# A change to a kernel

A Trainium2 kernel in raw Bass. Each change is traced through the code before it is run; then its result is given, and at the end why.

## The inputs

From the reference program:

~~~python
D_MODEL = 1024
BATCH = 1
SEQ = 256
DEPTH = 1
DEC_BATCH = 8
DEC_SEQ = 16
PAST_LEN = 128
CHUNK = 64
D_RNN = D_MODEL
N_LRU_BLOCKS = 16
LRU_BLOCK = D_RNN // N_LRU_BLOCKS
CONV_WIDTH = 4
LRU_C = 8.0
MLP_CHUNK = 128
N_MLP_GROUPS = 4
MLP_GROUP_DIM = D_MODEL // 8
D_MLP = N_MLP_GROUPS * MLP_GROUP_DIM
SPLITS = (D_RNN, 2 * D_RNN, 2 * D_RNN + D_MLP, 2 * D_RNN + 2 * D_MLP, 2 * D_RNN + 2 * D_MLP + D_MODEL)
N_IN = 2 * D_RNN + 2 * D_MLP + 2 * D_MODEL
N_EXPERTS = 32
TOP_K = 4
D_EXPERT = D_MODEL
SWIGLU_LIMIT = 7.0
SWIGLU_ALPHA = 1.702
MOE_BLOCK = 128
RMS_EPS = 1e-6
LN_EPS = 1e-5
kernel_name = "hawk_gmlp_moe_streaming_step"
_drawn_inputs = setup_inputs
def setup_inputs(seed: int = 0) -> dict:
    key = jax.random.key(seed)
    ks = iter(jax.random.split(key, 40))
    def nrm(shape, scale):
        return jax.random.normal(next(ks), shape, jnp.float32) * scale
    u_a = jax.random.uniform(next(ks), (DEPTH, D_RNN), jnp.float32, minval=0.9, maxval=0.999)
    return {
        "x_prompt": nrm((BATCH, SEQ, D_MODEL), 1.0),
        "x_sample": nrm((DEC_BATCH, DEC_SEQ, D_MODEL), 1.0),
        "state_conv": nrm((DEPTH, DEC_BATCH, CONV_WIDTH - 1, D_RNN), 1.0),
        "state_h": nrm((DEPTH, DEC_BATCH, D_RNN), 0.5),
        "norm1_g": 1.0 + nrm((DEPTH, D_MODEL), 0.02),
        "w_in": nrm((DEPTH, D_MODEL, N_IN), D_MODEL ** -0.5),
        "conv_w": nrm((DEPTH, CONV_WIDTH, D_RNN), CONV_WIDTH ** -0.5),
        "conv_b": nrm((DEPTH, D_RNN), 0.01),
        "w_rg": nrm((DEPTH, N_LRU_BLOCKS, LRU_BLOCK, LRU_BLOCK), LRU_BLOCK ** -0.5),
        "b_rg": nrm((DEPTH, D_RNN), 0.01),
        "w_ig": nrm((DEPTH, N_LRU_BLOCKS, LRU_BLOCK, LRU_BLOCK), LRU_BLOCK ** -0.5),
        "b_ig": nrm((DEPTH, D_RNN), 0.01),
        "lru_lambda": jnp.log(u_a) - jnp.log1p(-u_a),
        "ln_v_g": 1.0 + nrm((DEPTH, D_MLP), 0.02),
        "ln_v_b": nrm((DEPTH, D_MLP), 0.01),
        "w_s": nrm((DEPTH, N_MLP_GROUPS, MLP_CHUNK, MLP_CHUNK), MLP_CHUNK ** -0.5),
        "b_s": 1.0 + nrm((DEPTH, N_MLP_GROUPS, MLP_CHUNK), 0.1),
        "w_proj_a": nrm((DEPTH, D_RNN, D_MODEL), D_RNN ** -0.5),
        "w_proj_b": nrm((DEPTH, D_MLP, D_MODEL), D_MLP ** -0.5),
        "w_out": nrm((DEPTH, D_MODEL, D_MODEL), D_MODEL ** -0.5),
        "norm2_g": 1.0 + nrm((DEPTH, D_MODEL), 0.02),
        "w_router": nrm((DEPTH, D_MODEL, N_EXPERTS), D_MODEL ** -0.5),
        "b_router": nrm((DEPTH, N_EXPERTS), 0.01),
        "w_gate_up": nrm((DEPTH, N_EXPERTS, D_MODEL, 2 * D_EXPERT), D_MODEL ** -0.5),
        "b_gate_up": nrm((DEPTH, N_EXPERTS, 2 * D_EXPERT), 0.01),
        "w_down": nrm((DEPTH, N_EXPERTS, D_EXPERT, D_MODEL), D_EXPERT ** -0.5),
        "b_down": nrm((DEPTH, N_EXPERTS, D_MODEL), 0.01),
        "final_norm_g": 1.0 + nrm((D_MODEL,), 0.02),
    }
def setup_inputs(seed=0):
    import zlib
    import numpy as np
    out = dict(_drawn_inputs(seed))
    spreads = {}
    factors = {'b_rg': 23.801,
     'b_ig': 15.854,
     'ln_v_g': 2.831,
     'ln_v_b': 4.607,
     'b_gate_up': 8.0,
     'b_down': 8.0,
     'final_norm_g': 9.685}
    for name, (base, spread) in spreads.items():
        noise = np.random.default_rng([zlib.crc32(name.encode()), seed]).standard_normal(out[name].shape)
        drawn = base * np.exp(spread * noise) if base else spread * noise
        out[name] = __import__('jax').numpy.asarray(drawn.astype(out[name].dtype))
    for name, factor in factors.items():
        out[name] = (out[name] * factor).astype(out[name].dtype)
    return out
~~~

## The kernel

This version passes the check below. Parts that the changes do not touch are left out, as marked.

~~~python
from contextlib import ExitStack
import concourse.bass as bass
from concourse import mybir
ALU = mybir.AluOpType
ACT = mybir.ActivationFunctionType
F32 = mybir.dt.float32
F32R = mybir.dt.float32r
BF16 = mybir.dt.bfloat16
I32 = mybir.dt.int32
U32 = mybir.dt.uint32
AX_X = mybir.AxisListType.X
P = 128
D = 1024
CB = D // P
# ... lines 15 to 23 left out
NE = 32
TOPK = 4
LIMIT, ALPHA = 7.0, 1.702
RMS_EPS, LN_EPS = 1e-6, 1e-5
KB = 4
UC = 512
# ... lines 30 to 36 stand in the diff
Z_U = 2
PB_U = Z_U + 2 * NZ
# ... lines 39 to 45 stand in the diff
UNITS = ([((0, 1), PAIR)] + [(r, PAIR) for r in PAIR_RANKS[0:3]] + [((WIDE_RANK, NARROW_RANK), WIDE), (SOLO_RANKS[0:1], SOLO)]
         + [(r, PAIR) for r in PAIR_RANKS[3:7]] + [(SOLO_RANKS[1:2], SOLO)] + [(r, PAIR) for r in PAIR_RANKS[7:13]])
NU = len(UNITS)
LAST = NU - 1
LOADS = [EXP_U * sum(len(r) for r, _ in UNITS[:i_]) for i_ in range(NU + 1)]
OVER_STEP = 2 * SLOTS
OVER_SLOTS = tuple((LOADS[LAST] + m_) % RINGS for m_ in range(EXP_U))
OVER_ROWS = 5
OVER_GROUP = 8
OVER_GROUPS = -(-(T * TOPK // (SLOTS + 1)) // OVER_GROUP)
OVER_N = OVER_GROUP * OVER_GROUPS + 1
COMBINE_BANKS = (4, 6, 4)
def strips(shape):
    w = NE if shape is WIDE else SLOTS
    owner = [x for width, x in shape for _ in range(width // w)]
    return [(w * i, w, x) for i, x in enumerate(owner)]
# ... lines 62 to 67 left out
def hawk_gmlp_moe_streaming_step(
    nc, x_prompt, x_sample, state_conv, state_h, norm1_g, w_in, conv_w, conv_b, w_rg, b_rg, w_ig, b_ig,
    lru_lambda, ln_v_g, ln_v_b, w_s, b_s, w_proj_a, w_proj_b, w_out, norm2_g, w_router, b_router,
    w_gate_up, b_gate_up, w_down, b_down, final_norm_g,
    y_prompt, y_sample, new_conv_prompt, new_h_prompt, new_conv_sample, new_h_sample, new_v_sample,
):
    base = (nc.sbuf_base + 31) // 32 * 32
    with ExitStack() as ctx:
        def at(name, offset, shape, dt=F32):
            return nc.alloc_sbuf_tensor_at(name, shape, dt, offset=base + offset)
        def sem(name):
            return ctx.enter_context(nc.semaphore(name))
# ... lines 80 to 86 stand in the diff
        lru_a = at("lru_a", 81920, [P, CB // 2, T])
        wst = at("wst", 88064, [P, 2, MG, P])
        lng = at("lng", 92160, [P, DM])
        lnb = at("lnb", 79872, [P, DM])
        bsb = at("bsb", 71680, [P, MG, P])
        tmp = at("tmp", 94208, [P, CB // 2, T])
        state_out = at("state_out", 102400, [36, D])
        act_h = at("act_h", 102400, [P, CB, T], F32R)
        act_l = at("act_l", 114688, [P, CB, T], F32R)
        xt = at("xt", 102400, [P, CB, P])
        g1 = at("g1", 106496, [P, 2, UC])
        u1 = at("u1", 110592, [P, 2, UC])
        out_h = at("out_h", 106496, [P, D], F32R)
        out_l = at("out_l", 110592, [P, D], F32R)
# ... lines 101 to 106 left out
        xs = at("xs", 151552, [P, TT, D])
        bias_hl = at("bias_hl", 114688, [2 * NE, 2 * D], F32R)
        bdn = at("bdn", 184320, [3 * NE, D])
        bdn_hl = at("bdn_hl", 122880, [3 * NE, D], F32R)
        gate_b = at("gate_b", 163840, [P, CB, T])
        ws_raw = at("ws_raw", 163840, [P, 2, MG, P])
        state_in = at("state_in", 172032, [32, D])
# ... lines 114 to 126 left out
        ranked = at("ranked", 110592, [1, NE, NE])
# ... lines 128 to 130 left out
        bias_raw = at("bias_raw", 176128, [2 * NE, 2 * D])
# ... lines 132 to 134 left out
        y = at("y", 189440, [P, TT, D])
        lruw = at("lruw", 201728, [P, 2, CB, P])
        fnb = at("fnb", 205824, [P, D])
# ... lines 138 to 142 left out
        small = at("small", 211488, [P, 320])
# ... lines 144 to 147 left out
        h0 = small[:, 0:64].rearrange("p (c b) -> p c b", b=ST)
        st8 = small[:, 64:128]
# ... lines 150 to 174 left out
        over_v = at("over_v", 188416, [1, 3 * NE])
        xn2 = at("xn2", 126976, [P, TT, D])
        squares = at("squares", 201728, [P, D])
        squares3 = at("squares3", 126976, [P, 2, UC])
        lam8 = small[:, 128:152]
        bn = small[:, 152:170].rearrange("p (t k) -> p t k", k=6)
# ... lines 181 to 191 stand in the diff
        const_ready, pool_step, dve_step = sem("const_ready"), sem("pool_step"), sem("dve_step")
        zeroed = sem("zeroed")
        squared, rstd_in, rstd_out, xs_ready = sem("squared"), sem("rstd_in"), sem("rstd_out"), sem("xs_ready")
        rows_turned, rows_copied, xs_turned, xn_high, xn_ready = (
            sem("rows_turned"), sem("rows_copied"), sem("xs_turned"), sem("xn_high"), sem("xn_ready"))
        lam_in, lam_exp, lam_ln_in, lam_ln, lam_ready = (
            sem("lam_in"), sem("lam_exp"), sem("lam_ln_in"), sem("lam_ln"), sem("lam_ready"))
        z_ready, z_evac, conv_done = sem("z_ready"), sem("z_evac"), sem("conv_done")
        gates_mm, gates_read, decay_ready, mult_in, mult_ready, lru_ready, scanned = (
            sem("gates_mm"), sem("gates_read"), sem("decay_ready"), sem("mult_in"), sem("mult_ready"),
            sem("lru_ready"), sem("scanned"))
        vmix_read = sem("vmix_read")
        v_mm, v_read, ln_in, ln_out, v_ready = sem("v_mm"), sem("v_read"), sem("ln_in"), sem("ln_out"), sem("v_ready")
        ws_turned, ws_ready, vmix_mm, yb_ready = sem("ws_turned"), sem("ws_ready"), sem("vmix_mm"), sem("yb_ready")
        pb_mm, pb_read, pa_mm, mrg_ready, wo_mm, y_ready = (
            sem("pb_mm"), sem("pb_read"), sem("pa_mm"), sem("mrg_ready"), sem("wo_mm"), sem("y_ready"))
        st_packed, st_turned, st_ready = sem("st_packed"), sem("st_turned"), sem("st_ready")
        sq2, r2_in, r2_out, xn2_ready, y_turned, yt_ready, wr_loaded, wr_ready = (
            sem("sq2"), sem("r2_in"), sem("r2_out"), sem("xn2_ready"), sem("y_turned"), sem("yt_ready"),
            sem("wr_loaded"), sem("wr_ready"))
        logits_mm, top_ready, top_exp, mask_ready, pos_mm, post_mm, gat3_ready, gtab_ready = (
            sem("logits_mm"), sem("top_ready"), sem("top_exp"), sem("mask_ready"), sem("pos_mm"),
            sem("post_mm"), sem("gat3_ready"), sem("gtab_ready"))
        quarters_mm, quarters_ready = sem("quarters_mm"), sem("quarters_ready")
        gat_ready = sem("gat_ready")
        pick_ready, pick_used, sel_ready, sel_used = (
            sem("pick_ready"), sem("pick_used"), sem("sel_ready"), sem("sel_used"))
        order_ready, table_ready, column_ready, column_seen = (
            sem("order_ready"), sem("table_ready"), sem("column_ready"), sem("column_seen"))
        gathered, xt_ready, tg_ready, pick_tg_ready, out_ready, combined, y_added, gcol_ready = (
            sem("gathered"), sem("xt_ready"), sem("tg_ready"), sem("pick_tg_ready"), sem("out_ready"), sem("combined"),
            sem("y_added"), sem("gcol_ready"))
        wexp_used, gu_mm, clipped, up_clipped, silu_done, act_ready, act_turned, act_t_high, act_t_low = (
            sem("wexp_used"), sem("gu_mm"), sem("clipped"), sem("up_clipped"), sem("silu_done"), sem("act_ready"),
            sem("act_turned"), sem("act_t_high"), sem("act_t_low"))
        out_high, gate_ready = sem("out_high"), sem("gate_ready")
        r3_mean = sem("r3_mean")
        last_mm, last_high, last_low, last_combined, last_added = (
            sem("last_mm"), sem("last_high"), sem("last_low"), sem("last_combined"), sem("last_added"))
        sq3, r3_in, r3_out, out_final, stored = (
            sem("sq3"), sem("r3_in"), sem("r3_out"), [sem(f"out_final{t}") for t in range(TT)], sem("stored"))
# ... lines 233 to 240 stand in the diff
                return win[n % 2][:, :, c * UC:(c + 1) * UC]
            if n < PA_U:
                c = n - PB_U
                return wpb[0][:, :, c * UC:(c + 1) * UC]
# ... lines 245 to 253 stand in the diff
            if i < parts - 1:
                eng.wait_ge(ready, (parts - 1) * k + i + 1)
            else:
                eng.wait_ge(unit_used, unit + 1)
        samp_pad = xpad[:, :, PADP:].rearrange("p c (b j) -> p c b j", j=PADS)
        block = ctx.enter_context(nc.Block())
        @block.sync
        def _(sp):
# ... lines 262 to 264 left out
            for r, a in ((G1_R, norm1_g), (CBIAS_R, conv_b), (BRG_R, b_rg), (BIG_R, b_ig), (LAM_R, lru_lambda), (N2_R, norm2_g)):
# ... lines 266 to 269 left out
            def load_expert(n):
                sp.dma_start(exp_slot(n), exp_unit(n % 2, n // 2)).then_inc(exp_landed[n], 16)
            for n in range(MIX_U):
                if n >= MIX_RING:
                    sp.wait_ge(low_done, n - MIX_RING + 1)
                sp.dma_start(raw[:, n % MIX_RING], mix_unit(n)).then_inc(mix_landed[n % MIX_RING], 16)
# ... lines 276 to 318 stand in the diff
            for it in range(1, LAST):
                load_pass(LOADS[it], 0, ranked(it), lambda n: RINGS)
            sp.wait_ge(table_ready, 1)
            groups_on = sp.value_load(cnt_i[0:1, 0:1], min_val=0, max_val=OVER_GROUPS)
            with sp.Fori(0, OVER_GROUPS) as a:
                with sp.If(a < groups_on):
                    for b in range(OVER_GROUP):
# ... lines 326 to 332 stand in the diff
                sp.dma_start(dst, y[:, t, :]).then_inc(stored, 16)
            sp.wait_ge(stored, 8 * 16)
        @block.gpsimd
        def _(pool):
            step = [0]
            def link(ins):
# ... lines 339 to 352 left out
            for k, w in enumerate((w_rg, w_ig)):
# ... lines 354 to 373 left out
            link(pool.affine_select(out=onehot[:], in_=onehot[:], compare_op=ALU.not_equal, fill=1.0, base=-NE,
                                    pattern=[[-1, NE]], channel_multiplier=1))
            link(pool.affine_select(out=onehot[:], in_=onehot[:], compare_op=ALU.not_equal, fill=1.0, base=-2 * NE,
                                    pattern=[[-1, NE]], channel_multiplier=1))
            pool.affine_select(out=onehot[:], in_=onehot[:], compare_op=ALU.not_equal, fill=1.0, base=-3 * NE,
                               pattern=[[-1, NE]], channel_multiplier=1).then_inc(const_ready, 1)
# ... lines 380 to 385 stand in the diff
            pool.wait_ge(mrg_ready, CB)
            pool.dma_start(wr[:], w_router.rearrange("o (c p) e -> p (o c) e", p=P)).then_inc(wr_loaded, 16)
            for k in range(3):
                pool.dma_start(bdn[k * NE:(k + 1) * NE, :], b_down.rearrange("o e n -> (o e) n")).then_inc(late_loaded, 16)
            pool.wait_ge(const_ready, 5)
            link(pool.iota(iota_p[:], pattern=[[1, P]], base=int(FAR), channel_multiplier=0, allow_small_or_imprecise_dtypes=True))
# ... lines 392 to 403 left out
            def one_column(it, table, a):
                pool.wait_ge(pick_used, it)
                pool.tensor_copy(pos_e[:, :, 0:1], table[:, :, bass.ds(a, 1)]).then_inc(column_ready, 1)
            def two_columns(it, a, b):
                pool.wait_ge(pick_used, it)
                pool.tensor_copy(pos_e[:, :, 0:1], pos_q[:, :, bass.ds(a, 1)])
                pool.tensor_copy(pos_e[:, :, 1:2], pos_q[:, :, bass.ds(b, 1)]).then_inc(column_ready, 1)
            def gates_and_bias(it, a, b, split):
                pool.tensor_copy(gcol[:, :, 0:1, :], gtab[:, :, bass.ds(a, 1), :])
                pool.tensor_copy(gcol[:, :, 1:2, :], gtab[:, :, bass.ds(b, 1), :]).then_inc(gcol_ready, 1)
                pool.wait_ge(sel_used, it)
                pool.tensor_copy(sel[:, 0:split], onehot[0:2 * NE, bass.ds(a, 1)].broadcast_to([2 * NE, split]))
                pool.tensor_copy(sel[:, split:P], onehot[0:2 * NE, bass.ds(b, 1)].broadcast_to([2 * NE, P - split])).then_inc(sel_ready, 1)
            def prepare(it, unit):
                ranks, shape = UNITS[unit]
                ids = [pool.value_load(order_i[0:1, r:r + 1], min_val=0, max_val=NE - 1) for r in ranks]
                if len(ids) == 2:
                    two_columns(it, ids[0], ids[1])
                else:
                    one_column(it, pos_q, ids[0])
                picks(it, shape)
                gates_and_bias(it, ids[0], ids[-1], min(shape[0][0], 96))
# ... lines 426 to 429 left out
            for it in range(1, LAST):
                prepare(it, it)
            pool.wait_ge(table_ready, 1)
            groups_on = pool.value_load(cnt_i[0:1, 0:1], min_val=0, max_val=OVER_GROUPS)
            with pool.Fori(0, OVER_GROUPS) as a:
                with pool.If(a < groups_on):
                    for b in range(OVER_GROUP):
                        r, it = a * OVER_GROUP + b, a * OVER_GROUP + (LAST + b)
                        q = pool.value_load(over_q[0:1, bass.ds(r, 1)], min_val=0, max_val=3 * NE)
                        e = pool.value_load(over_e[0:1, bass.ds(r, 1)], min_val=0, max_val=NE - 1)
# ... lines 440 to 443 left out
            prepare(groups_on * OVER_GROUP + LAST, LAST)
        @block.scalar
        def _(act):
            def high(n):
                act.wait_ge(mix_landed[n % MIX_RING], 16 * (n // MIX_RING + 1))
                if n >= MIX_SPLIT:
                    act.wait_ge(unit_used, n - MIX_SPLIT + 1)
                act.activation(split_h[:, n % MIX_SPLIT], raw[:, n % MIX_RING], ACT.Copy).then_inc(high_done, 1)
# ... lines 452 to 459 left out
            for c in range(CB):
                act.wait_ge(xs_turned, c + 1)
                act.activation(act_h[:, c, :], ps[:, c, 0:T], ACT.Identity, scale=cols[:, G1_R + c:G1_R + c + 1]).then_inc(xn_high, 1)
# ... lines 463 to 468 left out
            def evacuate(c):
                for b in range(4):
                    wait_part(act, z_ready, 4, c, b, Z_U + 2 * c + 1)
                    src = ps[:, 4 * (c % 3 % 2) + b, 0:T]
                    if c < 2:
# ... lines 474 to 476 left out
                        continue
# ... lines 478 to 480 left out
            def sigmoids(hf):
                for k, (dst, r) in enumerate(((lru_r, BRG_R), (lru_i, BIG_R))):
# ... lines 483 to 490 left out
            def decays(hf):
                act.wait_ge(lam_ready, 1)
                act.wait_ge(gates_read, 2 * hf + 1)
                for b in range(4):
                    act.activation(lru_a[:, b], lru_r[:, b], ACT.Exp, scale=st8[:, 48 + 4 * hf + b:49 + 4 * hf + b])
                for b in range(4):
                    i_ = act.activation(lru_r[:, b], lru_r[:, b], ACT.Tanh, scale=st8[:, 56 + 4 * hf + b:57 + 4 * hf + b])
# ... lines 498 to 517 left out
            for n in range(PB_U + 3, MIX_U):
                high(n)
            act.preload_act_table(ACT.Sqrt)
            def square(k, t):
                n = TT * k + t
                act.wait_ge(y_ready, n + 1)
                if n >= 2:
                    act.wait_ge(sq2, n - 1)
                act.activation(squares[:, UC * (n % 2):UC * (n % 2) + UC], y[:, t, UC * k:UC * k + UC], ACT.Square,
                               accum_out=rt[:, 48 + n:49 + n]).then_inc(sq2, 1)
            def evacuate_turned(k, t):
                act.wait_ge(y_turned, TT * k + t + 1)
# ... lines 530 to 536 stand in the diff
                evacuate_turned(0, t)
            square(1, 0)
            evacuate_turned(1, 0)
            square(1, 1)
            act.wait_ge(r2_in, 1)
            act.activation(rt[:, 8:10], rt[:, 4:6], ACT.Sqrt).then_inc(r2_out, 1)
            evacuate_turned(1, 1)
            act.wait_ge(quarters_mm, 1)
            act.activation(logits_q[:], ps[:, 3, 0:T], ACT.Copy).then_inc(quarters_ready, 1)
            act.wait_ge(unit_used, MIX_U)
# ... lines 547 to 550 left out
            act.activation(rt[:, 10:11], rt[:, 6:7], ACT.Sqrt).then_inc(r2_out, 1)
# ... lines 552 to 555 left out
            act.wait_ge(top_ready, TT)
            for t in range(TT):
                i_ = act.activation(ex[:, t], lg[:, t], ACT.Exp, bias=rt[:, 16 + t:17 + t])
            i_.then_inc(top_exp, 1)
            act.preload_act_table(ACT.Silu)
            def evacuate_tokens(it, halves_):
# ... lines 562 to 568 stand in the diff
                    act.wait_ge(clipped, it * 2 + (j + 1))
                    act.activation(g1[:, j], g1[:, j], ACT.Silu, scale=ALPHA).then_inc(silu_done, 1)
                if last:
                    act.preload_act_table(ACT.Sqrt)
                else:
                    evacuate_tokens(it + 1, (0,))
                act.wait_ge(act_turned, it * 2 + 1)
                act.activation(act_t[:, 0:4, :].rearrange("p c s -> p (c s)"), ps[:, 0, :], ACT.Copy).then_inc(act_t_high, 1)
                if not last:
                    evacuate_tokens(it + 1, (1,))
                act.wait_ge(gate_ready, it + 1)
                if last:
                    for c in range(2):
                        act.wait_ge(last_mm, c + 1)
                        act.activation(out_h[:, UC * c:UC * c + UC], ps[:, 6 + c, :], ACT.Copy, scale=gate_now[:, 0:1]).then_inc(last_high, 1)
                    return
# ... lines 585 to 590 stand in the diff
            act.wait_ge(table_ready, 1)
            groups_on = act.value_load(cnt_i[0:1, 0:1], min_val=0, max_val=OVER_GROUPS)
            with act.Fori(0, OVER_GROUPS) as a:
                with act.If(a < groups_on):
                    for b in range(OVER_GROUP):
                        experts_pass(a * OVER_GROUP + (LAST + b), a * (OVER_GROUP * EXP_U) + (LOADS[LAST] + b * EXP_U), 1, False)
                act.nop()
            experts_pass(groups_on * OVER_GROUP + LAST, groups_on * (OVER_GROUP * EXP_U) + LOADS[LAST], len(UNITS[LAST][0]), True)
            for n in range(2 * TT):
# ... lines 600 to 603 left out
                act.activation(squares3[:, n % 2], y[:, t, UC * c:UC * c + UC], ACT.Square, accum_out=rt[:, 32 + n:33 + n]).then_inc(sq3, 1)
            for ts in (slice(0, 2), slice(2, 3)):
                act.wait_ge(r3_in, 1 if ts.start == 0 else 2)
                act.activation(rt[:, 40 + ts.start:40 + ts.stop], rt[:, 44 + ts.start:44 + ts.stop], ACT.Sqrt).then_inc(r3_out, 1)
        @block.vector
        def _(dve):
# ... lines 610 to 614 left out
            def low(n):
                dve.wait_ge(high_done, n + 1)
                dve.tensor_tensor(split_l[:, n % MIX_SPLIT], raw[:, n % MIX_RING],
                                  split_h[:, n % MIX_SPLIT].bitcast(F32), ALU.subtract).then_inc(low_done, 1)
            dve.wait_ge(squared, TT)
            link(dve.tensor_scalar(st8[:, 4:4 + TT], st8[:, 0:TT], 1.0 / D, RMS_EPS, ALU.mult, ALU.add))
# ... lines 621 to 626 left out
            dve.tensor_copy(n2c, ps[:, 0, N2_R:ROWS])
# ... lines 628 to 672 left out
            def lru(hf):
                cs = slice(4 * hf, 4 * hf + 4)
# ... lines 675 to 694 left out
            def lru_split(hf):
                cs = slice(4 * hf, 4 * hf + 4)
                dve.wait_ge(unit_used, PB_U)
# ... lines 698 to 760 left out
            for k in range(2):
                for b in range(4):
                    c = 4 * k + b
                    wait_part(dve, pa_mm, 4, k, b, PA_U + 2 * k + 1)
# ... lines 765 to 775 left out
            def add_mix(k, t):
                wait_part(dve, wo_mm, TT, k, t, WO_U + 2 * k + 1)
                dve.tensor_tensor(y[:, t, UC * k:UC * k + UC], y[:, t, UC * k:UC * k + UC], ps[:, 4 * (1 - k) + t, :],
                                  ALU.add).then_inc(y_ready, 1)
            def mean_square(ts, squared_parts, done):
                n, m = ts.start, ts.stop
                dve.wait_ge(sq2, squared_parts)
                link(dve.tensor_tensor(rt[:, n:m], rt[:, 48 + n:48 + m], rt[:, 48 + TT + n:48 + TT + m], ALU.add))
                link(dve.tensor_scalar(rt[:, 4 + n:4 + m], rt[:, n:m], 1.0 / D, RMS_EPS, ALU.mult, ALU.add))
                dve.reciprocal(rt[:, 4 + n:4 + m], rt[:, 4 + n:4 + m]).then_inc(r2_in, 1)
            def top_four(t):
                dve.wait_ge(r2_out, 1 if t < 2 else 2)
                dve.wait_ge(logits_mm, t + 1)
                link(dve.scalar_tensor_tensor(out=lg[:, t], in0=ps[:, LOGIT_BANKS[t], 0:NE], scalar=rt[:, 8 + t:9 + t], in1=brb[:],
# ... lines 790 to 794 left out
                dve.tensor_scalar(rt[:, 16 + t:17 + t], mx[:, t, 0:1], -1.0, None, ALU.mult).then_inc(top_ready, 1)
# ... lines 796 to 803 left out
            dve.tensor_tensor(wr[:], wr[:], n2c.unsqueeze(2).broadcast_to([P, CB, NE]), ALU.mult).then_inc(wr_ready, 1)
# ... lines 805 to 809 left out
            mean_square(slice(0, 2), TT + 2, 1)
# ... lines 811 to 817 left out
            mean_square(slice(2, 3), 2 * TT, 2)
# ... lines 819 to 834 left out
            link(dve.tensor_reduce(rt[:, 20:20 + TT], ex[:], AX_X, ALU.add))
            link(dve.reciprocal(rt[:, 24:24 + TT], rt[:, 20:20 + TT]))
            link(dve.tensor_tensor(gat[:], ex[:], rt[:, 24:24 + TT].unsqueeze(2).broadcast_to([P, TT, NE]), ALU.mult))
# ... lines 838 to 847 left out
            def split_of(unit):
                return 96 if UNITS[unit][1] is WIDE else SLOTS
# ... lines 850 to 861 left out
            link(dve.tensor_tensor(ranked[:], rank[0:1].unsqueeze(1).broadcast_to([1, NE, NE]),
                                   iota_s[0:1, 0:NE].unsqueeze(2).broadcast_to([1, NE, NE]), ALU.is_equal))
            link(dve.tensor_tensor(ranked[:], ranked[:], iota_s[0:1, 0:NE].unsqueeze(1).broadcast_to([1, NE, NE]), ALU.mult))
            link(dve.tensor_reduce(order_f[:], ranked[:], AX_X, ALU.add))
            dve.tensor_copy(order_i[:], order_f[:]).then_inc(order_ready, 1)
            def over_counts():
# ... lines 868 to 882 left out
                link(dve.scalar_tensor_tensor(out=groups[:], in0=iota_s[0:1, 0:OVER_GROUPS], scalar=float(OVER_GROUP),
# ... lines 884 to 888 left out
            def over_tables(row):
                    flat_found = found[:].rearrange("p j e -> p (j e)")
                    for dst, idx in ((over_q, iota_s[0:1, 1:3 * NE + 1].unsqueeze(1).broadcast_to([1, OVER_ROWS, 3 * NE])),
# ... lines 892 to 894 left out
                        flat = over_eq[:] if dst is over_q else over_eq[:].rearrange("p n (j e) -> p (n j) e", e=NE)
# ... lines 896 to 898 left out
                        if dst is over_q or row + OVER_ROWS < OVER_N:
# ... lines 900 to 906 left out
            def experts_pass(it, used, loads, split, table_row=None):
                for t in range(TT):
                    add_to_tokens(it, t)
                if table_row is not None:
                    over_tables(table_row)
                for j in range(2):
# ... lines 913 to 919 stand in the diff
                    dve.wait_ge(silu_done, it * 2 + (j + 1))
                    dve.scalar_tensor_tensor(out=u1[:, j], in0=u1[:, j], scalar=1.0, in1=g1[:, j],
                                             op0=ALU.add, op1=ALU.mult).then_inc(act_ready, 1)
                dve.wait_ge(act_turned, it * 2 + 2)
                dve.tensor_copy(act_t[:, 4:8, :].rearrange("p c s -> p (c s)"), ps[:, 1, :]).then_inc(act_t_low, 1)
# ... lines 925 to 927 left out
                if not split:
                    dve.wait_ge(gate_ready, it + 1)
                    for c in range(2):
                        dve.wait_ge(last_high, c + 1)
                        dve.scalar_tensor_tensor(out=out_l[:, UC * c:UC * c + UC], in0=ps[:, 6 + c, :], scalar=gate_now[:, 0:1],
                                                 in1=out_h[:, UC * c:UC * c + UC].bitcast(F32), op0=ALU.mult, op1=ALU.subtract).then_inc(last_low, 1)
# ... lines 934 to 939 left out
            for it in range(LAST):
                table_row = OVER_ROWS * (it - 1) if 0 < it <= OVER_N // OVER_ROWS else None
                experts_pass(it, LOADS[it], len(UNITS[it][0]), split_of(it + 1), table_row)
                if it == 0:
                    over_counts()
            groups_on = dve.value_load(cnt_i[0:1, 0:1], min_val=0, max_val=OVER_GROUPS)
            with dve.Fori(0, OVER_GROUPS) as a:
                with dve.If(a < groups_on):
                    for b in range(OVER_GROUP):
                        experts_pass(a * OVER_GROUP + (LAST + b), a * (OVER_GROUP * EXP_U) + (LOADS[LAST] + b * EXP_U), 1, SLOTS)
                dve.nop()
            last = groups_on * OVER_GROUP + LAST
            experts_pass(last, groups_on * (OVER_GROUP * EXP_U) + LOADS[LAST], len(UNITS[LAST][0]), None)
            dve.wait_ge(y_added, last * TT + TT)
            for n in range(2 * TT):
                c, t = n // TT, n % TT
                dve.wait_ge(last_combined, n + 1)
                dve.tensor_tensor(y[:, t, UC * c:UC * c + UC], y[:, t, UC * c:UC * c + UC], ps[:, 2 * t + c, :], ALU.add).then_inc(last_added, 1)
            for ts in (slice(0, 2), slice(2, 3)):
                n, m = ts.start, ts.stop
                dve.wait_ge(sq3, TT + m)
                link(dve.tensor_tensor(rt[:, 44 + n:44 + m], rt[:, 32 + n:32 + m], rt[:, 32 + TT + n:32 + TT + m], ALU.add))
                link(dve.tensor_scalar(rt[:, 44 + n:44 + m], rt[:, 44 + n:44 + m], 1.0 / D, RMS_EPS, ALU.mult, ALU.add))
                dve.reciprocal(rt[:, 44 + n:44 + m], rt[:, 44 + n:44 + m]).then_inc(r3_in, 1)
            dve.wait_ge(fnb_loaded, 16)
            for t, roots in ((0, 1), (1, 1), (2, 2)):
                dve.wait_ge(r3_out, roots)
                dve.scalar_tensor_tensor(out=y[:, t, :], in0=y[:, t, :], scalar=rt[:, 40 + t:41 + t], in1=fnb[:],
                                         op0=ALU.mult, op1=ALU.mult).then_inc(out_final[t], 1)
        @block.tensor
        def _(pe):
# ... lines 971 to 995 left out
            def channel_unit(slot, k_blocks, bank, act_hl, start, stop, ready=None, before=None):
                x_h, x_l = act_hl
                for b in range(4):
                    if before:
                        before(b)
                    for j in range(KB):
                        cols_ = slice(b * P, (b + 1) * P)
                        i_ = three(ps[:, bank + b, 0:T], split_h[:, slot, j, cols_], split_l[:, slot, j, cols_],
                                   x_h[:, k_blocks + j, :], x_l[:, k_blocks + j, :], start and j == 0, stop and j == KB - 1)
                    if b == 3:
                        i_.then_inc(unit_used, 1)
                    elif ready:
                        i_.then_inc(ready, 1)
            for h in range(2):
                pe.wait_ge(xn_ready, 4 * (h + 1))
                pe.wait_ge(low_done, h + 1)
                for t in range(TT):
                    for j in range(KB):
                        ts_ = slice(t * P, (t + 1) * P)
                        i_ = three(ps[:, t, :], act_h[:, KB * h + j, ts_], act_l[:, KB * h + j, ts_],
                                   split_h[:, h, j, :], split_l[:, h, j, :], h == 0 and j == 0, h == 1 and j == KB - 1)
                    if t == TT - 1:
                        i_.then_inc(unit_used, 1)
                    elif h:
                        i_.then_inc(v_mm, 1)
            def z_chunk(c, c_in_group, low_needed, bank_wait):
                for h in range(2):
                    pe.wait_ge(low_done, low_needed + (h + 1))
# ... lines 1024 to 1058 left out
            for k in range(2):
                pe.wait_ge(low_done, PB_U + k + 1)
                pe.wait_ge(z_evac, 4 * (9 + k))
                channel_unit((PB_U + k) % MIX_SPLIT, 0, 4 * (1 - k), (yb_h, yb_l), True, True, pb_mm)
            for k in range(2):
                for h in range(2):
                    n = PA_U + 2 * k + h
                    pe.wait_ge(lru_ready, h + 1)
                    pe.wait_ge(low_done, n + 1)
                    channel_unit(n % MIX_SPLIT, KB * h, 4 * (1 - k), (act_h, act_l), h == 0, h == 1, pa_mm if h else None,
                                 (lambda b: pe.wait_ge(pb_read, 4 * k + b + 1)) if h == 0 else None)
            def mix_tokens(k, h, t, js=range(KB)):
                n = WO_U + 2 * k + h
                pe.wait_ge(low_done, n + 1)
                pe.wait_ge(mrg_ready, 4 * (h + 1))
                for j in js:
                    ts_ = slice(t * P, (t + 1) * P)
# ... lines 1076 to 1078 left out
                if js[-1] == KB - 1:
                    if t == TT - 1:
                        i_.then_inc(unit_used, 1)
                    elif h:
                        i_.then_inc(wo_mm, 1)
            def turn_tokens(k, t):
# ... lines 1085 to 1087 left out
                for c in range(4):
                    i_ = pe.transpose(ps[:, 4 + t, c * P:(c + 1) * P], y[:, t, UC * k + c * P:UC * k + (c + 1) * P], ident[:])
# ... lines 1090 to 1140 left out
            pe.wait_ge(xn2_ready, TT)
            def gather(it):
                pe.wait_ge(pick_ready, it + 1)
                for c in range(CB):
                    for t in range(TT):
                        i_ = pe.matmul(ps[:, 4 + c // 4, c % 4 * P:(c % 4 + 1) * P], xn2[:, t, c * P:(c + 1) * P],
# ... lines 1147 to 1155 left out
            def combine(it, t):
                for k in range(2):
                    o = ps[:, COMBINE_BANKS[t] + k, :]
                    pe.matmul(o, pick_tg[:, t * P:(t + 1) * P], out_h[:, UC * k:UC * k + UC], start=True, stop=False)
                    i_ = pe.matmul(o, pick_tg[:, t * P:(t + 1) * P], out_l[:, UC * k:UC * k + UC], start=False, stop=True)
                i_.then_inc(combined, 1)
            def down_bias(t):
                for k in range(2):
                    i_ = pe.matmul(ps[:, COMBINE_BANKS[t] + k, :], gat_t[:, t * P:(t + 1) * P], bdn_hl[:, UC * k:UC * k + UC], start=True, stop=True)
# ... lines 1165 to 1173 left out
                    if t == 2:
                        pe.wait_ge(y_added, it * TT + 1)
                    if first:
                        down_bias(t)
                    else:
                        combine(it - 1, t)
# ... lines 1180 to 1192 stand in the diff
                    i_ = pe.matmul(ps[:, b, :], sel[:], bias_hl[:, UC * b:UC * b + UC], start=True, stop=False)
# ... lines 1194 to 1208 stand in the diff
                        add_up(it, first, (2,))
                if not last:
                    pe.wait_ge(y_added, it * TT + TT)
                    gather(it + 1)
                turn(it, 0)
                turn(it, 1)
                if not last:
# ... lines 1216 to 1236 stand in the diff
            pe.wait_ge(gat3_ready, 1)
            for t in range(TT):
                i_ = pe.transpose(ps[0:3 * NE, 6, t * P:(t + 1) * P], gat3[:, t].rearrange("p k e -> p (k e)"), ident[:])
            i_.then_inc(post_mm, 1)
            for it in range(LAST):
                experts_pass(it, LOADS[it], None, len(UNITS[it][0]), UNITS[it][1], it == 0, False)
            pe.wait_ge(table_ready, 1)
            groups_on = pe.value_load(cnt_i[0:1, 0:1], min_val=0, max_val=OVER_GROUPS)
            with pe.Fori(0, OVER_GROUPS) as a:
                with pe.If(a < groups_on):
                    for b in range(OVER_GROUP):
                        experts_pass(a * OVER_GROUP + (LAST + b), LOADS[LAST], a * OVER_GROUP + b, 1, SOLO, False, False)
                pe.nop()
            done = groups_on * OVER_GROUP + (LAST + 1)
            experts_pass(groups_on * OVER_GROUP + LAST, LOADS[LAST], groups_on * OVER_GROUP, len(UNITS[LAST][0]), UNITS[LAST][1], False, True)
            pe.wait_ge(pick_tg_ready, done)
            pe.wait_ge(y_added, done * TT)
            for c in range(2):
                pe.wait_ge(last_low, c + 1)
                for t in range(TT):
                    o = ps[:, 2 * t + c, :]
                    pe.matmul(o, pick_tg[:, t * P:(t + 1) * P], out_h[:, UC * c:UC * c + UC], start=True, stop=False)
                    pe.matmul(o, pick_tg[:, t * P:(t + 1) * P], out_l[:, UC * c:UC * c + UC], start=False, stop=True).then_inc(last_combined, 1)
_INS = ['x_prompt', 'x_sample', 'state_conv', 'state_h', 'norm1_g', 'w_in', 'conv_w', 'conv_b', 'w_rg', 'b_rg',
        'w_ig', 'b_ig', 'lru_lambda', 'ln_v_g', 'ln_v_b', 'w_s', 'b_s', 'w_proj_a', 'w_proj_b', 'w_out', 'norm2_g',
        'w_router', 'b_router', 'w_gate_up', 'b_gate_up', 'w_down', 'b_down', 'final_norm_g']
_OUTS = [((1, SEQ, D), 'float32'), ((ST, SF, D), 'float32'), ((1, 1, CW - 1, D), 'float32'), ((1, 1, D), 'float32'),
         ((1, ST, CW - 1, D), 'float32'), ((1, ST, D), 'float32'), ((1, ST, SF, DM), 'float32')]
def kernel(**inputs):
# ... lines 1266 to 1275 left out
    for i, (shape, dtype) in enumerate(_OUTS):
# ... lines 1277 to 1281 left out
~~~

## The check

Each version is built for the chip and then run in the instruction-level simulator with its race detector on. The run must end, and the outputs must be finite and agree with the reference within bounds. A version can fail by a data race, a semaphore race, a deadlock, NaN or inf, wrong values, a read of memory that it has not written, or a refusal by the build. The simulator fills memory that was never written with NaN and refuses most reads of bytes that still belong to an earlier tile.

## Change 1, to the kernel above

~~~diff
--- before.py
+++ after.py
@@ -30,7 +30,7 @@
 MIX_RING = 2
 MIX_SPLIT = 3
 SLOTS = 64
-RING_AT = (65536, 73728, 81920, 90112, 155648, 163840, 49152, 57344, 0, 24576, 8192, 32768, 16384, 40960, 139264, 147456)
+RING_AT = (65536, 81920, 155648, 49152, 0, 16384, 32768, 139264)
 RINGS = len(RING_AT)
 IN_CHUNKS = [5, 0, 1, 2, 3, 4, 6, 7, 8, 9]
 NZ = len(IN_CHUNKS) - 1
@@ -39,7 +39,8 @@
 PA_U = PB_U + 2
 WO_U = PA_U + 4
 MIX_U = WO_U + 4
-EXP_U = 12
+GU_U, DN_U = 4, 2
+EXP_U = GU_U + DN_U
 WIDE_RANK, NARROW_RANK, SOLO_RANKS = 2, NE - 1, (3, 4)
 PAIR_RANKS = [(r, r + 1) for r in range(5, NE - 1, 2)]
 PAIR, SOLO, WIDE = ((64, 0), (64, 1)), ((128, 0),), ((96, 0), (32, 1))
@@ -80,7 +81,7 @@
         split_h = at("split_h", 0, [P, MIX_SPLIT, KB, UC], F32R)
         split_l = at("split_l", 24576, [P, MIX_SPLIT, KB, UC], F32R)
         raw = at("raw", 49152, [P, MIX_RING, KB, UC])
-        wexp = [at(f"wexp{i}", offset, [P, 2 * D]) for i, offset in enumerate(RING_AT)]
+        wexp = [at(f"wexp{i}", offset, [P, 4 * D]) for i, offset in enumerate(RING_AT)]
         x_in = at("x_in", 126976, [P, TT, D])
         lru_r = at("lru_r", 65536, [P, CB // 2, T])
         lru_i = at("lru_i", 73728, [P, CB // 2, T])
@@ -181,11 +182,12 @@
         bnm = small[:, 170:176].rearrange("p (t k) -> p t k", k=2)
         rt = small[:, 192:256]
         n2c = small[:, 256:264]
+        n2p = small[:, 264:272]
         ps = ctx.enter_context(nc.psum_tensor("ps", [P, 8, 512], F32))
         x_loaded, rows_loaded = [sem(f"x_loaded{t}") for t in range(TT)], sem("rows_loaded")
         lruw_loaded, ws_loaded, ln_loaded = sem("lruw_loaded"), sem("ws_loaded"), sem("ln_loaded")
         late_loaded, y_loaded, bias_loaded = sem("late_loaded"), sem("y_loaded"), sem("bias_loaded")
-        fnb_loaded = sem("fnb_loaded")
+        fnb_loaded, n2p_loaded = sem("fnb_loaded"), sem("n2p_loaded")
         mix_landed = [sem(f"mix_landed{i}") for i in range(MIX_RING)]
         exp_landed = [sem(f"exp_landed{i}") for i in range(RINGS)]
         high_done, low_done, unit_used = sem("high_done"), sem("low_done"), sem("unit_used")
@@ -233,8 +235,8 @@
         def halves(w):
             return w.rearrange("o (h j p) n -> (o h) p j n", j=KB, p=P)
         win, wpa, wpb, wout = halves(w_in), halves(w_proj_a), halves(w_proj_b), halves(w_out)
-        wgu = w_gate_up.rearrange("o e (k p) n -> (o e) k p n", p=P)
-        wdn = w_down.rearrange("o e (m p k) n -> (o e) m p (k n)", k=2, p=P)
+        wgu = w_gate_up.rearrange("o e (m p k) n -> (o e) m p (k n)", k=2, p=P)
+        wdn = w_down.rearrange("o e (m p k) n -> (o e) m p (k n)", k=4, p=P)
         def mix_unit(n):
             if n < PB_U:
                 c = IN_CHUNKS[n // 2]
@@ -245,9 +247,9 @@
             w, m = (wpa, n - PA_U) if n < WO_U else (wout, n - WO_U)
             return w[m % 2][:, :, m // 2 * UC:(m // 2 + 1) * UC]
         def exp_unit(e, m):
-            if m < CB:
+            if m < GU_U:
                 return wgu[bass.ds(e, 1), m].rearrange("o p n -> (o p) n")
-            return wdn[bass.ds(e, 1), m - CB].rearrange("o p n -> (o p) n")
+            return wdn[bass.ds(e, 1), m - GU_U].rearrange("o p n -> (o p) n")
         def exp_slot(unit):
             return wexp[unit % RINGS][:]
         def wait_part(eng, ready, parts, k, i, unit):
@@ -276,43 +278,38 @@
                 if n == PA_U:
                     sp.wait_ge(v_ready, 1)
                     sp.dma_start(new_v_sample.rearrange("o b s d -> (o b s) d"), v[:, 2, :]).then_inc(stored, 16)
-                if n in (PA_U + 1, PA_U + 3, PA_U + 5, PA_U + 7):
+                if n in (PA_U + 1, PA_U + 4):
                     sp.wait_ge(st_packed, 2)
-                    load_expert((n - PA_U - 1) // 2)
+                    load_expert((n - PA_U - 1) // 3)
             sp.wait_ge(yb_ready, 1)
             sp.wait_ge(stored, 16)
             for t in range(2):
                 sp.dma_start(y[:, t, :], x_prompt[:, t * P:(t + 1) * P, :].rearrange("o p d -> (o p) d")).then_inc(y_loaded, 16)
             sp.dma_start(y[:, 2, :], x_sample.rearrange("b s d -> (b s) d")).then_inc(y_loaded, 16)
             sp.wait_ge(mrg_ready, CB)
-            load_expert(4)
-            load_expert(5)
-            sp.wait_ge(low_done, MIX_U - 1)
-            load_expert(6)
+            load_expert(2)
             sp.wait_ge(low_done, MIX_U)
-            load_expert(7)
-            sp.wait_ge(unit_used, MIX_U - 2)
-            load_expert(8)
-            load_expert(9)
+            load_expert(3)
             sp.wait_ge(st_ready, 1)
             sp.dma_start(new_conv_prompt.rearrange("o b k d -> (o b k) d"), state_out[0:3, :]).then_inc(stored, 16)
             sp.dma_start(new_conv_sample.rearrange("o b k d -> (o b k) d"), state_out[3:27, :]).then_inc(stored, 16)
             sp.dma_start(new_h_prompt.rearrange("o b d -> (o b) d"), state_out[27:28, :]).then_inc(stored, 16)
             sp.dma_start(new_h_sample.rearrange("o b d -> (o b) d"), state_out[28:36, :]).then_inc(stored, 16)
             sp.wait_ge(unit_used, MIX_U - 1)
-            load_expert(10)
-            load_expert(11)
+            load_expert(4)
             sp.wait_ge(unit_used, MIX_U)
-            for n in range(12, RINGS):
+            for n in range(5, RINGS):
                 load_expert(n)
             for n in range(RINGS, 2 * EXP_U):
                 sp.wait_ge(wexp_used, n - RINGS + 1)
                 sp.dma_start(exp_slot(n), exp_unit(n % 2, n // 2)).then_inc(exp_landed[n % RINGS], 16)
             sp.wait_ge(order_ready, 1)
-            def load_pass(unit, later, ids, ring):
+            def load_pass(unit, later, ids, ring, last=False):
                 for n in range(EXP_U * len(ids)):
                     m, x = n // len(ids), n % len(ids)
                     sp.wait_ge(wexp_used, later + (unit + n - ring(n) + 1))
+                    if last and m == EXP_U - 1:
+                        continue
                     sp.dma_start(exp_slot(unit + n), exp_unit(ids[x], m)).then_inc(exp_landed[(unit + n) % RINGS], 16)
             def ranked(it):
                 return [sp.value_load(order_i[0:1, r:r + 1], min_val=0, max_val=NE - 1) for r in UNITS[it][0]]
@@ -326,7 +323,12 @@
                         e = sp.value_load(over_e[0:1, bass.ds(a * OVER_GROUP + b, 1)], min_val=0, max_val=NE - 1)
                         load_pass(LOADS[LAST], a * (OVER_GROUP * EXP_U) + b * EXP_U, [e], lambda n: EXP_U)
                 sp.nop()
-            load_pass(LOADS[LAST], groups_on * (OVER_GROUP * EXP_U), ranked(LAST), lambda n: EXP_U if n < EXP_U else RINGS)
+            ids = ranked(LAST)
+            load_pass(LOADS[LAST], groups_on * (OVER_GROUP * EXP_U), ids, lambda n: EXP_U if n < EXP_U else RINGS, True)
+            for h in range(2):
+                for x in range(2):
+                    n, cols_ = LOADS[NU] - 2 + x, slice(2 * D * h, 2 * D * (h + 1))
+                    sp.dma_start(exp_slot(n)[:, cols_], exp_unit(ids[x], EXP_U - 1)[:, cols_]).then_inc(exp_landed[n % RINGS], 16)
             for t, dst in ((0, y_prompt[:, 0:P, :].rearrange("o p d -> (o p) d")), (1, y_prompt[:, P:2 * P, :].rearrange("o p d -> (o p) d")),
                            (2, y_sample.rearrange("b s d -> (b s) d"))):
                 sp.wait_ge(out_final[t], 1)
@@ -380,6 +382,7 @@
             pool.dma_start(brb[:], b_router.broadcast_to([P, NE])).then_inc(late_loaded, 16)
             pool.wait_ge(gates_mm, 4)
             pool.dma_start(fnb[:], final_norm_g.rearrange("(o d) -> o d", o=1).broadcast_to([P, D])).then_inc(fnb_loaded, 16)
+            pool.dma_start(n2p.rearrange("p (m k) -> p m k", k=2), norm2_g.rearrange("o (m p k) -> p (o m) k", k=2, p=P)).then_inc(n2p_loaded, 16)
             pool.wait_ge(unit_used, PA_U)
             for k in range(2):
                 pool.dma_start(bias_raw[k * NE:(k + 1) * NE, :], b_gate_up.rearrange("o e n -> (o e) n")).then_inc(bias_loaded, 16)
@@ -530,7 +533,8 @@
                 act.activation(yt[:, 4 * k:4 * k + 4, t * P:(t + 1) * P],
                                ps[:, 4 + t, :].rearrange("p (c t) -> p c t", t=P), ACT.Copy).then_inc(yt_ready, 1)
             def normalise(t):
-                act.activation(xn2[:, t, :], y[:, t, :], ACT.Copy, scale=rt[:, 8 + t:9 + t]).then_inc(xn2_ready, 1)
+                act.activation(xn2[:, t, :].rearrange("p (m k q) -> p m k q", k=2, q=P), y[:, t, :].rearrange("p (m q k) -> p m k q", k=2, q=P),
+                               ACT.Copy, scale=rt[:, 8 + t:9 + t]).then_inc(xn2_ready, 1)
             for t in range(TT):
                 square(0, t)
             for t in range(TT):
@@ -562,7 +566,7 @@
                 for k in halves_:
                     act.wait_ge(gathered, it * 2 + (k + 1))
                     for c in range(4):
-                        i_ = act.activation(xt[:, 4 * k + c, :], ps[:, 4 + k, c * P:(c + 1) * P], ACT.Copy, scale=n2c[:, 4 * k + c:4 * k + c + 1])
+                        i_ = act.activation(xt[:, 4 * k + c, :], ps[:, 4 + k, c * P:(c + 1) * P], ACT.Copy, scale=n2p[:, 4 * k + c:4 * k + c + 1])
                     i_.then_inc(xt_ready, 1)
             def experts_pass(it, used, loads, last):
                 for j in range(2):
@@ -585,6 +589,7 @@
                 act.wait_ge(wexp_used, used + EXP_U * loads)
                 act.activation(out_h[:], ps[:, 6:8, :].rearrange("p a b -> p (a b)"), ACT.Copy, scale=gate_now[:, 0:1]).then_inc(out_high, 1)
             act.wait_ge(stored, 5 * 16)
+            act.wait_ge(n2p_loaded, 16)
             evacuate_tokens(0, (0, 1))
             for it in range(LAST):
                 experts_pass(it, LOADS[it], len(UNITS[it][0]), False)
@@ -913,7 +918,7 @@
                     if j == 0:
                         dve.wait_ge(gu_mm, it + 1)
                     else:
-                        dve.wait_ge(wexp_used, used + CB * loads)
+                        dve.wait_ge(wexp_used, used + GU_U * loads)
                     dve.tensor_scalar(g1[:, j], ps[:, j, :], LIMIT, None, ALU.min).then_inc(clipped, 1)
                     dve.tensor_scalar(u1[:, j], ps[:, 2 + j, :], LIMIT, -LIMIT, ALU.min, ALU.max).then_inc(up_clipped, 1)
                     dve.wait_ge(up_clipped, it * 2 + (j + 1))
@@ -1180,13 +1185,13 @@
             def turn(it, j):
                 pe.wait_ge(act_ready, it * 2 + (j + 1))
                 for c in range(4):
-                    rows_ = u1[:, j, 2 * P * (c // 2):2 * P * (c // 2 + 1)].rearrange("p (q k) -> p k q", k=2)[:, c % 2, :]
+                    rows_ = u1[:, j].rearrange("p (q k) -> p k q", k=4)[:, c, :]
                     i_ = pe.transpose(ps[:, j, c * P:(c + 1) * P], rows_, ident[:])
                 i_.then_inc(act_turned, 1)
             def experts_pass(it, unit, later, experts, shape, first, last):
-                def landed(n):
+                def landed(n, part=0):
                     slot, turn_ = (unit + n) % RINGS, (unit + n) // RINGS + 1
-                    pe.wait_ge(exp_landed[slot], later * 16 + 16 * turn_ if later is not None and slot in OVER_SLOTS else 16 * turn_)
+                    pe.wait_ge(exp_landed[slot], later * 16 + (16 * turn_ + part) if later is not None and slot in OVER_SLOTS else 16 * turn_ + part)
                 pe.wait_ge(tg_ready, it + 1)
                 pe.wait_ge(sel_ready, it + 1)
                 for b in range(4):
@@ -1194,15 +1199,18 @@
                 i_.then_inc(sel_used, 1)
                 pe.wait_ge(xt_ready, it * 2 + 2)
                 for k in range(CB):
-                    for x in range(experts):
-                        landed(experts * k + x)
+                    if k % 2 == 0:
+                        for x in range(experts):
+                            landed(experts * (k // 2) + x)
                     for b in (0, 2, 1, 3):
                         for s0, w, x in strips(shape):
+                            at_ = 2 * D * (k % 2) + UC * b
                             i_ = pe.matmul(ps[s0:s0 + w, b, :], xt[:, k, s0:s0 + w],
-                                           wexp[(unit + experts * k + x) % RINGS][:, UC * b:UC * b + UC], start=False, stop=k == CB - 1)
+                                           wexp[(unit + experts * (k // 2) + x) % RINGS][:, at_:at_ + UC], start=False, stop=k == CB - 1)
                         if k == CB - 1 and b == 2:
                             i_.then_inc(gu_mm, 1)
-                    i_.then_inc(wexp_used, experts)
+                    if k % 2 == 1:
+                        i_.then_inc(wexp_used, experts)
                     if k == 1:
                         add_up(it, first, (0, 1))
                     if k == 3:
@@ -1216,21 +1224,24 @@
                     token_gates(it + 1)
                 pe.wait_ge(act_t_high, it + 1)
                 pe.wait_ge(act_t_low, it + 1)
-                for m in range(CB // 2):
+                for m in range(DN_U):
                     for x in range(experts):
-                        landed(experts * (CB + m) + x)
-                    steps = [(kk, c) for kk in range(2) for c in range(2)]
-                    if last and m == CB // 2 - 1:
-                        steps = [(kk, c) for c in range(2) for kk in range(2)]
-                    for kk, c in steps:
-                        k = 2 * m + kk
+                        landed(experts * (GU_U + m) + x)
+                    steps = [(kk, c) for kk in range(4) for c in range(2)]
+                    if last and m == DN_U - 1:
+                        steps = steps[0:4] + [(kk, c) for c in range(2) for kk in range(2, 4)]
+                    for n, (kk, c) in enumerate(steps):
+                        k = 4 * m + kk
+                        if last and m == DN_U - 1 and n == 4:
+                            for x in range(experts):
+                                landed(experts * (GU_U + m) + x, 16)
                         for s0, w, x in strips(shape):
                             i_ = pe.matmul(ps[s0:s0 + w, 6 + c, :], act_t[:, k, s0:s0 + w],
-                                           wexp[(unit + experts * (CB + m) + x) % RINGS][:, D * kk + UC * c:D * kk + UC * c + UC],
+                                           wexp[(unit + experts * (GU_U + m) + x) % RINGS][:, D * kk + UC * c:D * kk + UC * c + UC],
                                            start=k == 0, stop=k == CB - 1)
                         if last and k == CB - 1:
                             i_.then_inc(last_mm, 1)
-                    if not last or m < CB // 2 - 1:
+                    if not last or m < DN_U - 1:
                         i_.then_inc(wexp_used, experts)
             gather(0)
             token_gates(0)
~~~

### Trace

1. Hunks in order.
- `RING_AT` goes from 16 slots of 8192 bytes to 8 of 16384; `RINGS` = 8.
- `GU_U, DN_U = 4, 2`, so `EXP_U` = 6.
- `wexp` becomes `[P, 4 * D]`.
- `n2p = small[:, 264:272]` and semaphore `n2p_loaded` are new.
- `wgu` and `wdn` interleave rows by 2 and by 4; `exp_unit` splits at `GU_U`.
- SP prefetch points are regrouped. `load_pass` gains `last`, which skips m = 5; that unit is then loaded in two column halves per expert.
- Pool loads `n2p`.
- Scalar: `normalise` permutes columns, `evacuate_tokens` scales by `n2p`, and there is one new wait.
- Vector: `used + GU_U * loads`.
- PE: `turn`, `landed(n, part)`, and the gate-up and down loops.

2. Slot bytes. 4·1024·4 = 16384. The slots cover 65536–98304, 155648–172032, 49152–65536, 0–49152 and 139264–155648, the same bytes as the old sixteen. There is no overlap and no growth.

3. Early loads over the mixer's buffers. PB_U = 2+18 = 20, PA_U = 22, WO_U = 26, MIX_U = 30.
- Slot 3 (49152–65536) is both `raw` entries and waits `low_done` 30, so both are finished.
- Slot 4 (0–16384) is `split_h` entries 0 and 1, last used by units 27 and 28. `unit_used >= 29` covers them.
- Slots 5 and 6 hold the remaining split entries and, with slot 7, follow `unit_used >= 30`.
- Slot 2 follows `mrg_ready`, as the old slots 4 and 5 did.

4. Do slots 0 and 1 go out too early? Slot 0 is issued at n = 23 and now includes `lru_i` and `lnb`. Slot 1 goes at n = 26 (`low_done >= 25`) and includes `lru_a`, `wst`, `lng` and `tmp`, which earlier went out at n = 27 and 29. Both still follow `sp.wait_ge(st_packed, 2)`. Whether the last reads of these buffers precede that increment lies in lines left out, so this stays open and carries no verdict.

5. Row permutation, gate-up. `wgu` gives partition p, piece k the row 256m+2p+k. `normalise` writes position 256m+128k+q from element 256m+2q+k, so chunk c = 2m+k, lane q holds that same row. `n2p` column 2m+k holds `norm2_g[256m+2p+k]`. PE uses `experts * (k // 2) + x` with `at_ = 2 * D * (k % 2) + UC * b`; for k = 5, b = 3 that is m = 2, columns 3584–4096. The indices agree. Both activation operands are [P, 4, 2, 128], three free dims, in SBUF.

6. Down. `turn` takes hidden index 512j+4q+c into `act_t` chunk 4j+c. `wdn` row 512m+4p+kk meets k = 4m+kk. Columns `D * kk + UC * c` end at 4096. The values agree.

7. Is `n2p` written before it is read? Pool's DMA shapes are [128, 4, 2] on both sides, and Scalar waits `n2p_loaded` 16 before `evacuate_tokens(0, (0, 1))`. Whether another view uses columns 264:272 is in lines left out.

8. Ring arithmetic. The units hold 32 ranks; `LOADS[16]` = 180 and `LOADS[17]` = 192. 180 % 8 = 4, so `OVER_SLOTS` = 4, 5, 6, 7, 0, 1.
- First loads: n = 8..11 wait `wexp_used` 1..4, and pass 0 raises it by 2 at k = 1, 3, 5 and 7, so they proceed.
- Overflow pass 0, n = 0 waits 175, and slot 4's previous unit is 172. At n = 5 it waits 180, which passes 0–15 reach.
- Last pass: n = 6 waits later+179 for slot 2 (unit 178); n = 7 waits later+180 for slot 3 (unit 179); n = 8 waits later+181 for slot 4 (this pass's n = 0); n = 10 and 11 wait later+183 and later+184, then skip. No cycle of waits appears.

9. Counts on `exp_landed`. Unit 190 uses slot 190 % 8 = 6, with turn_ 190//8+1 = 24. Slot 6 has had 23 main loads (units 6 to 182) plus `later` overflow loads. The first half should bring it to 16·later+384 and the second to 16·later+400. `landed(n, 16)` asks for the latter. The totals match, so PE does not hang.

10. Does each half have its own meaning on that semaphore? SP runs `for h in range(2): for x in range(2):`, issuing slot 6 half 0, slot 7 half 0, slot 6 half 1, slot 7 half 1. No wait stands between them. Every one ends in `.then_inc(exp_landed[n % RINGS], 16)`, so two DMAs are in flight on `exp_landed[6]`, and two on `exp_landed[7]`.

11. PE waits for 16·later+384 at the start of m = 1, then reads `wexp[6]` columns 0–2048 for kk = 0 and 1. From 16·later+368 that wait needs 16 increments, and half 1 can supply some or all of them. The Trainium skill's DMA page says that a DMA's 16 counts come from engines finishing independently, that completion is not FIFO per issuing engine, and that two in-flight DMAs sharing one semaphore let the intermediate wait pass before the first has landed. It asks for one semaphore per in-flight slot. Sharing the SP queue therefore does not close this.

12. Does another wait order the halves? SP's only earlier waits are on `wexp_used`, which protect the slot's old contents. PE's second wait, at `n == 4`, comes after the kk = 0 and 1 matmuls. Elsewhere in the printed expert loads, a slot's next load follows a `wexp_used` wait, which implies that PE saw the previous landing; only the new split breaks this. The access pattern is static, so the fault exists with `groups_on` = 0 as well.

13. Remaining places. Vector's `used + GU_U * loads` equals the gate-up total: 8 for a pair. In the last pass m = 1, steps run kk 0 and 1 over both c, then c = 0 with kk 2 and 3, then c = 1; k = 7 raises `last_mm` twice, as Scalar expects. The last m does not raise `wexp_used`, and Scalar returns before needing it.

14. Weighing. Layout, permutation and totals hold. The intermediate wait on `exp_landed[6]` and `[7]`, which increments of either half can meet, is present on every run of the last pass. The unseen `st_packed` ordering is only a possibility. The expected failure is a semaphore race at the split final down-weight load; stale bytes in the kk = 0 and 1 reads would be its consequence.

Verdict before the run: it fails with a semaphore race (chance of passing: 14 in 100).

### Result

The version failed with a semaphore race.

~~~text
SemaphoreRace: PE (I-12183) waits for semaphore $120 exp_landed6 >= 384, which can be met by SP (I-2155) (incremented it to 384) and also by SP (I-2165) (incremented it to 400): on hardware the wait may pass after either.
~~~

## Trying a fix

Steps 10 and 11 found this: SP's I-2155 and I-2165 are the two halves on `exp_landed6`, raising it to 384 and 400, and PE's I-12183 is the wait for 384. The second halves need semaphores of their own; `exp_landed7` has the same slip.

~~~diff
--- before.py
+++ after.py
@@ -191,4 +191,5 @@
         mix_landed = [sem(f"mix_landed{i}") for i in range(MIX_RING)]
         exp_landed = [sem(f"exp_landed{i}") for i in range(RINGS)]
+        tail_landed = [sem(f"tail_landed{x}") for x in range(2)]
         high_done, low_done, unit_used = sem("high_done"), sem("low_done"), sem("unit_used")
         const_ready, pool_step, dve_step = sem("const_ready"), sem("pool_step"), sem("dve_step")
@@ -329,5 +330,5 @@
                 for x in range(2):
                     n, cols_ = LOADS[NU] - 2 + x, slice(2 * D * h, 2 * D * (h + 1))
-                    sp.dma_start(exp_slot(n)[:, cols_], exp_unit(ids[x], EXP_U - 1)[:, cols_]).then_inc(exp_landed[n % RINGS], 16)
+                    sp.dma_start(exp_slot(n)[:, cols_], exp_unit(ids[x], EXP_U - 1)[:, cols_]).then_inc(tail_landed[x] if h else exp_landed[n % RINGS], 16)
             for t, dst in ((0, y_prompt[:, 0:P, :].rearrange("o p d -> (o p) d")), (1, y_prompt[:, P:2 * P, :].rearrange("o p d -> (o p) d")),
                            (2, y_sample.rearrange("b s d -> (b s) d"))):
@@ -1235,5 +1236,5 @@
                         if last and m == DN_U - 1 and n == 4:
                             for x in range(experts):
-                                landed(experts * (GU_U + m) + x, 16)
+                                pe.wait_ge(tail_landed[x], 16)
                         for s0, w, x in strips(shape):
                             i_ = pe.matmul(ps[s0:s0 + w, 6 + c, :], act_t[:, k, s0:s0 + w],
~~~

Only first halves now raise `exp_landed[6]` and `[7]` in the last pass, so 384 stands for columns 0–2048 alone. Each `tail_landed[x]` gets one DMA and one wait for 16 before kk = 2 and 3. The two added semaphores are fewer than the eight that the shorter ring freed. A hidden overlap at `n2p` or in the early loads of slots 0 and 1 remains possible, but the message arose late in the kernel, which makes it less likely. Chance of passing: 87 in 100.

The patched version passed the check.

The run confirms the two `tail_landed` semaphores in the simulator; the patched version was not run on a chip. It cures the fault, adds no order between the halves and costs two semaphores; `part` in `landed` is now unused. One forecast line is false: "Only first halves now raise `exp_landed[6]` and `[7]` in the last pass". Whole units 182 and 183 raise them there too, and are used before the halves are issued.

## Why change 1 failed

The message says that either half can meet the wait for 384, and the Trainium skill's DMA page says that a wait on a semaphore shared by two DMAs in flight can pass before the first has landed. An increment that a wait does not count is safe when it is ordered after the wait, or after the increments that the wait counted; two DMAs that SP issues with no wait between them have neither order. Before the change a slot's next load followed a `wexp_used` wait, and so PE's wait for the previous landing.

On a chip the first-half wait could pass on counts from the second half, and the kk = 0 and 1 matmuls could read stale columns. The DMA page reports such stale reads on trn2; not run here.

The trace in hindsight. The verdict before the run was right. Steps 10 and 11 decided it, and step 9's counts match the message at `later` = 0. Step 12's "The access pattern is static" is false of the DRAM side, which `ids[x]` picks at run time; the slots and semaphores are static, so its conclusion stands. Its "SP's only earlier waits are on `wexp_used`" holds for the loads of the last pass alone: SP also waits earlier on `order_ready` and `table_ready`, and neither orders the halves. Step 4 rested on left-out lines about `st_packed`; the patched version keeps those early loads and passes, which settles that doubt for the simulator only. Step 7's alias question stood on left-out lines too, and the patch leaves `n2p` alone, so the same holds for it.

To carry over. When several DMAs raise one semaphore and a wait counts only some of them, check that every increment that the wait does not count is ordered after the wait, or after the increments that it counts. Being issued from one queue gives neither order; where neither holds, a semaphore for each DMA, as here, removes the race.
